# A two-layer YOCO decoder with mLSTM, differential attention and MLP blocks

A Trainium2 kernel in Tile, and a series of changes to it. Each change is traced through the code, then its result is given.

The kernel runs adaptive norms, an mLSTM layer, a differential-attention layer and two MLPs over 1024 tokens and 1024 features. Matmul weights arrive by DMA from the sync queue into the nine slots of `wp`, and `split` makes a rounded high part on ScalarE and a remainder on VectorE, so that `mm3` forms each product from three F32R matmuls. In `mlp`, seven of the eight hidden groups use a seven-product 2×2 scheme: `quad_out` builds the moving operands from squared Relu outputs, `pair_load` builds the stationary combinations, and `down` adds the products into `xt`; the last group uses plain `gemm`. Scratch tiles share tag `"s"` of the `np_` pool, and a slot is free again only after the last reader of its tile. The scheduler orders engines by the recorded reads and writes of each tile.

## The inputs

The reference program's inputs, by name, type and shape:

~~~text
x: float32 [1, 1024, 1024]
c: float32 [1, 1024]
positions: int32 [1, 1024]
ada_w: float32 [2, 1024, 6144]
ada_b: float32 [2, 6144]
norm_mix_g: float32 [2, 1024]
norm_mlp_g: float32 [2, 1024]
mlp_w_up: float32 [2, 1024, 4096]
mlp_w_down: float32 [2, 4096, 1024]
mlstm_w_in: float32 [1, 1024, 3080]
mlstm_b_gates: float32 [1, 2, 4]
mlstm_head_g: float32 [1, 1024]
mlstm_w_out: float32 [1, 1024, 1024]
kv_norm_g: float32 [1024]
kv_ada_w: float32 [1024, 2048]
kv_ada_b: float32 [2048]
kv_w: float32 [1024, 2048]
diff_w_q: float32 [1, 1024, 1024]
diff_lambda: float32 [1, 4, 64]
diff_subln_g: float32 [1, 128]
diff_w_out: float32 [1, 1024, 1024]
final_norm_g: float32 [1024]
~~~

## The kernel

This version passes the check below. Parts that the changes do not touch are left out, as marked.

~~~python
import math
from contextlib import ExitStack
import concourse.bass as bass
import concourse.tile as tile
from concourse import mybir
from concourse._compat import with_exitstack
F32 = mybir.dt.float32
F32R = mybir.dt.float32r
I32 = mybir.dt.int32
AF = mybir.ActivationFunctionType
ALU = mybir.AluOpType
AX = mybir.AxisListType
PSUM = bass.MemoryType.PSUM
DRAM = bass.MemoryType.DRAM
P = 128
T = 1024
D = 1024
NB = D // P
HT = 512
AH, DK, DV = 4, 128, 256
VW = DV + 2
NC = T // P
BH, BD, BV = 8, 64, 128
FN = 4
FG = 8
FFG = (FN,) * FG
PSEQ = ((0, 1), (0, 2), (0, 5), (0, 6), (1, 1), (0, 7), (1, 5), (0, 3), (1, 6), (0, 4), (1, 2), (2, 1), (1, 7), (2, 5),
        (1, 3), (2, 6), (1, 4), (2, 2), (3, 1), (2, 7), (3, 5), (2, 3), (3, 6), (2, 4), (3, 2), (3, 7), (3, 3), (3, 4))
AHEAD, LAG, FULL, FILL0 = 2, 2, 5, 3
CUT = 256
LSZ = (2, 2, 1, 3)
QKORD = (2, 3, 4, 0, 1, 5, 6, 7)
QKPASS = ((((0, 0), (0, 1), (0, 2)), (3, 4)), (((0, 3), (0, 4)), ()), (((1, 0), (1, 1), (1, 2)), ()),
# ... lines 34 to 36 left out
LN_EXP = "natural_log_exp_and_others"
NG = 2 * AH
EPS = 1e-6
SUB_EPS = 1e-5
LAM_INIT = 0.8 - 0.6 * math.exp(-0.3 * (2 - 1))
BIG = 1e30
V_ADAB, V_KVB, V_NMIX, V_NMLP, V_KVN, V_FIN, V_HEAD, V_SUB, V_FREQ = 0, 96, 112, 128, 144, 152, 160, 168, 169
NVEC = 170
C_ID, C_TRI, C_LO, C_HI, C_LAST, C_CAUS, C_NEG = range(7)
NCST = 7
CK = 1
@with_exitstack
def tile_yoco(ctx: ExitStack, tc: tile.TileContext, x, c, pos, cst, vec, bg, lp, ada,
              w_in, w_v0, w_v, w_o, w_mo, w_kv, w_vb, w_q, w_do, w_up, w_dn, out):
    nc = tc.nc
    pe, act, dve, sp = nc.tensor, nc.scalar, nc.vector, nc.sync
    cp = ctx.enter_context(tc.tile_pool(name="cp", bufs=1))
    wp = ctx.enter_context(tc.tile_pool(name="wp", bufs=9))
    dr = ctx.enter_context(tc.tile_pool(name="dr", bufs=1, space=DRAM))
    pools = {}
    def gps():
        return pools["g"].tile([P, HT], F32, tag="g", name="gps")
    def nps():
        return pools["n"].tile([P, HT], F32, tag="n", name="nps")
    def ctile(shape, name, dt=F32):
        return cp.tile(shape, dt, tag=name, name=name)
    def f32(ap):
        return ap.bitcast(F32)
    silp = ExitStack()
    sil = silp.enter_context(tc.tile_pool(name="silp", bufs=1, side="right")).tile([P, D], F32, tag="sil", name="sil")
# ... lines 67 to 80 left out
    tdr = dr.tile([2, 8, T], F32, tag="tdr", name="tdr")
    xdr = dr.tile([P, 2, NB, HT], F32, tag="xdr", name="xdr")
    kdr = dr.tile([2, 2 * BH, BD, T], F32, tag="kdr", name="kdr")
    qdr = dr.tile([2 * BH, 2, BD, T], F32, tag="qdr", name="qdr")
    odr = dr.tile([2, BH, 2, P, HT], F32, tag="odr", name="odr")
    rdr = dr.tile([2, HT], F32, tag="rdr", name="rdr")
    vdr = dr.tile([BH, P, NC, BV], F32, tag="vdr", name="vdr")
    def silu(dst, src, tmp):
        last = act.activation(tmp, src, AF.Sigmoid)
        with tc.issue_after(last.ins):
            act.preload_act_table_set(LN_EXP)
        dve.tensor_tensor(out=dst, in0=src, in1=tmp, op=ALU.mult)
    stmp = wp.tile([P, D], F32, tag="w", name="stmp")
    silu(sil, sil, stmp)
    first = ExitStack()
    ap0 = first.enter_context(tc.tile_pool(name="ap0", bufs=7))
    def rotary_tables():
        with ExitStack() as ph:
            rp = ph.enter_context(tc.tile_pool(name="rp", bufs=1))
            w = T // 16
            pi = rp.tile([P, w], I32, tag="pi", name="pi")
            sp.dma_start(out=pi, in_=pos.rearrange("(c t) -> c t", t=w).partition_broadcast(8))
            ang = rp.tile([P, w], F32, tag="ang", name="ang")
            cos = rp.tile([P, w], F32, tag="cos", name="cos")
            sin = rp.tile([P, w], F32, tag="sin", name="sin")
            dve.tensor_copy(out=ang, in_=pi)
            dve.tensor_scalar(out=ang, in0=ang, scalar1=vc[:, V_FREQ:V_FREQ + 1], scalar2=None, op0=ALU.mult)
            MAGIC = 12582912.0
# ... lines 109 to 126 left out
    def ada_bias(n):
        dve.tensor_tensor(out=mod[:, n - 7:n + 1], in0=mod[:, n - 7:n + 1],
                          in1=vc[:, V_ADAB + n - 7:V_ADAB + n + 1], op=ALU.add)
    def ada_tile(n):
        r = wp.tile([P, D], F32, tag="w", name="adar")
        sp.dma_start(out=r, in_=ada[n])
        dve.tensor_tensor_reduce(r, r, sil, 1.0, 0.0, ALU.mult, ALU.add, mod[:, n:n + 1])
    pend = [n for n in range(16, 48)] + [n for n in range(96, 112)] + [n for n in range(48, 96)]
    def bgwork(k=1):
        for _ in range(k):
            if pend:
                n = pend.pop(0)
                ada_tile(n)
                if n % 8 == 7:
                    ada_bias(n)
    def mcol(l, which, nb):
        return mod[:, l * 48 + which * 8 + nb:l * 48 + which * 8 + nb + 1]
    def scale_cols(slot, sc0, g0):
        dve.scalar_tensor_tensor(acol[:, slot, :], mod[:, sc0:sc0 + 8], 1.0, vc[:, g0:g0 + 8], ALU.add, ALU.mult)
    def split(ph, pl, src):
        act.copy(out=ph, in_=src)
        dve.tensor_tensor(out=pl, in0=src, in1=f32(ph), op=ALU.subtract)
    def wload(src, shape, nbg=1, pool=None):
        r = wp.tile(shape, F32, tag="w", name="wraw")
        sp.dma_start(out=r, in_=src)
        h = (pool or wp).tile(shape, F32R, tag="w", name="wh")
        l = (pool or wp).tile(shape, F32R, tag="w", name="wl")
        split(h, l, r)
        bgwork(nbg)
        return h, l
    def mm3(ps, wh, wl, a, b, first, last, more=False):
        pe.matmul(ps, lhsT=wh, rhs=a, start=first, stop=False, skip_group_check=more)
        pe.matmul(ps, lhsT=wh, rhs=b, start=False, stop=False, skip_group_check=more)
        pe.matmul(ps, lhsT=wl, rhs=a, start=False, stop=last, skip_group_check=more)
    def cut(t, part, k):
        if isinstance(part, int):
            return t[:, part, k]
        half, c0, c1 = part
        return t[:, half, k, c0:c1]
    def cut1(t, part):
        return t if isinstance(part, int) else t[:, 0:part[2] - part[1]]
    def cuta(part):
        return acc[part] if isinstance(part, int) else acc[part[0]][:, part[1]:part[2]]
    def yhk(part, k):
        return cut(yh, part, k)
    def ylk(part, k):
        return cut(yl, part, k)
    def gemm(srcs, nk, ah, al, consume, nbg=1, halves=(0, 1), first=2, hooks=None,
             after=None, joint=None, sizes=None):
        sizes = list(sizes or [first])
# ... lines 177 to 179 left out
        def load(g):
            return [wload(srcs[i], [P, nk, P], nbg) for i in g]
        nxt = load(groups[0])
        for gi, g in enumerate(groups):
# ... lines 184 to 195 left out
            for pi, cells in enumerate(passes):
# ... lines 197 to 203 left out
                for h in halves:
# ... lines 205 to 207 left out
                    if idx:
                        consume(g[idx[0]], h, [held.pop((h, i)) for i in idx])
                        if after and idx[-1] == n - 1 and (gi, h) in after:
                            after[gi, h]()
    def token_steps(src, w, consume, nbg=1, hook=None):
        ws = [wload(src[j], [P, 4, w], nbg) for j in range(2)]
        for tb in range(NC):
# ... lines 215 to 224 left out
            if tb == 3 and hook:
                hook()
    def token_major(*args, **kw):
        for _ in token_steps(*args, **kw):
            pass
    added, rings = [None], []
    def sumsq(np_, src, part, first):
        a = cuta(part)
        if first:
            act.activation(a, src, AF.Square)
        else:
            s = cut1(np_.tile([P, HT], F32, tag="s", name="sq"), part)
            act.activation(s, src, AF.Square)
            added[0] = dve.tensor_tensor(out=a, in0=a, in1=s, op=ALU.add)
    def rstd_of(np_, part, ps=None):
        if ps is None:
            ps = cut1(nps(), part)
            pe.matmul(ps, lhsT=one, rhs=cuta(part), start=True, stop=True)
        v = cut1(np_.tile([P, HT], F32, tag="s", name="nv"), part)
        q = cut1(np_.tile([P, HT], F32, tag="s", name="nq"), part)
        half, c0, c1 = (part, 0, HT) if isinstance(part, int) else part
        if np_ in rings:
            r = np_.tile([P, HT], F32, tag="s", name="rb")[:, 0:c1 - c0]
        else:
            r = np_.tile([P, HT], F32, tag=f"rb{half}{c0}", name="rb", bufs=1)[:, 0:c1 - c0]
        act.activation(r, ps, AF.Ln, bias=epsc, scale=1.0 / D)
        act.activation(r, r, AF.Exp, scale=-0.5)
        act.activation(q, r, AF.Square)
        dve.tensor_scalar(out=v, in0=ps, scalar1=1.0 / D, scalar2=EPS, op0=ALU.mult, op1=ALU.add)
        dve.scalar_tensor_tensor(v, q, -0.5, v, ALU.mult, ALU.mult)
        dve.scalar_tensor_tensor(r, v, 1.5, r, ALU.add, ALU.mult)
        return r
    def modulate1(np_, xt, rb, half, k, a, b):
        z = np_.tile([P, HT], F32, tag="s", name="z")
        dve.scalar_tensor_tensor(z, xt[:, half, k], a, rb, ALU.mult, ALU.mult)
        act.activation(yh[:, half, k], z, AF.Identity, bias=b)
        dve.scalar_tensor_tensor(yl[:, half, k], z, b, f32(yh[:, half, k]), ALU.add, ALU.subtract)
    def modulate(np_, xt, rb, half, slot, shift):
        for k in range(NB):
            modulate1(np_, xt, rb, half, k, acol[:, slot, k:k + 1], shift(k))
    def rstd_small(lp2, d1, n):
        r = lp2.tile([P, n], F32, tag="r", name="r")
        w2 = lp2.tile([P, n], F32, tag="w2", name="w2")
        act.activation(r, d1, AF.Ln)
        act.activation(r, r, AF.Exp, scale=-0.5)
        dve.tensor_tensor(out=w2, in0=r, in1=r, op=ALU.mult)
        dve.scalar_tensor_tensor(w2, w2, -0.5, d1, ALU.mult, ALU.mult)
        dve.scalar_tensor_tensor(r, w2, 1.5, r, ALU.add, ALU.mult)
        return r
    def load_x(xt, src):
        for half in range(2):
            for k in range(0, NB, 4):
                sp.dma_start(out=xt[:, half, k:k + 4], in_=src[:, half, k:k + 4])
    start = ExitStack()
    xp = start.enter_context(tc.tile_pool(name="xp", bufs=1, side="right"))
    np_ = start.enter_context(tc.tile_pool(name="np0", bufs=3, side="right"))
    prep = start.enter_context(tc.tile_pool(name="prep", bufs=4, side="right"))
    pools["g"] = start.enter_context(tc.tile_pool(name="pg0", bufs=6, space=PSUM))
    pools["n"] = start.enter_context(tc.tile_pool(name="pn0", bufs=2, space=PSUM))
    xt = xp.tile([P, 2, NB, HT], F32, tag="x", name="x")
    with first:
        def ada_pair(k):
            for n in (k, 8 + k):
                r = ap0.tile([P, D], F32, tag="r", name="adar")
# ... lines 289 to 298 left out
        acc[1] = ap0.tile([P, HT], F32, tag="acc", name="acc", bufs=1)
        def norm0(half):
            ps = nps()
            for k in range(NB):
                q = ap0.tile([P, HT], F32, tag="q", name="sq", bufs=4)
                act.activation(q, xt[:, half, k], AF.Square)
                if half == 0:
                    pe.matmul(ps, lhsT=one, rhs=q, start=k == 0, stop=k == NB - 1)
                elif k:
                    nc.gpsimd.tensor_tensor(out=acc[1], in0=q0 if k == 1 else acc[1], in1=q, op=ALU.add)
                else:
                    q0 = q
            return rstd_of(np_, half, ps if half == 0 else None)
        def mod0(half, k):
            modulate1(np_, xt, rbs[half], half, k, acol[:, 0, k:k + 1], mod[:, k:k + 1])
        def load_half(half):
            for k in range(0, NB, 4):
                sp.dma_start(out=xt[:, half, k:k + 4], in_=x[:, half, k:k + 4])
# ... lines 317 to 336 left out
    mp = mps.enter_context(tc.tile_pool(name="mp", bufs=1))
    qT = mp.tile([P, AH, T], F32, tag="qT", name="qT")
    kT = mp.tile([P, AH, T], F32, tag="kT", name="kT")
    gt = mp.tile([P, NC, NG], F32, tag="gt", name="gt")
    bgt = mp.tile([P, NG], F32, tag="bgt", name="bgt")
    sp.dma_start(out=bgt, in_=bg.partition_broadcast(P))
    with start:
        def qk_out(g, half, pss):
            for i, ps in enumerate(pss):
                nb = g + i
                if nb < AH:
                    o = act.copy(out=qT[:, nb, half * HT:half * HT + HT], in_=ps)
                else:
                    o = act.mul(out=kT[:, nb - AH, half * HT:half * HT + HT], in_=ps, mul=float(DK ** -0.5))
            gate.append(o)
# ... lines 352 to 366 left out
    vp = vps.enter_context(tc.tile_pool(name="vp", bufs=1, side="right"))
    va = vp.tile([P, NC, AH, VW], F32, tag="va", name="va")
    dve.memset(va[:, :, :, DV:], 1.0)
    def transposed(half, psum):
        for vb in range(NB):
            ps = psum(vb)
            h, v0 = vb // 2, (vb % 2) * P
            for q in range(4):
                pe.transpose(ps[:, q * P:(q + 1) * P], va[:, half * 4 + q, h, v0:v0 + P], ident)
            g = vc[:, V_HEAD + vb:V_HEAD + vb + 1]
            act.mul(out=yh[:, half, vb], in_=ps, mul=g)
            dve.scalar_tensor_tensor(yl[:, half, vb], ps, g, f32(yh[:, half, vb]), ALU.mult, ALU.subtract)
    with ExitStack() as ph:
        pools["g"] = ph.enter_context(tc.tile_pool(name="pg1", bufs=3, space=PSUM))
        pm = ph.enter_context(tc.tile_pool(name="pm", bufs=1, space=PSUM))
        cm = ph.enter_context(tc.tile_pool(name="cmp", bufs=1)).tile([P, C_NEG - CK, P], F32, tag="cm", name="cm")
        sp.dma_start(out=cm, in_=cst[:, CK:C_NEG])
        def v_out(h):
            off = NG if h == 0 else 0
            def f(tb, ps):
                act.copy(out=va[:, tb, h, 0:DV], in_=ps[:, off:])
                if h == 0:
                    dve.tensor_tensor(out=gt[:, tb], in0=ps[:, 0:NG], in1=bgt, op=ALU.add)
            return f
        token_major(w_v0, DV + NG, v_out(0))
        def small(name):
            return mp.tile([P, NC, AH], F32, tag=name, name=name)
# ... lines 394 to 408 left out
        def flat(t):
            return t.rearrange("p c h -> p (c h)")
        with ExitStack() as ph1:
            trp = ph1.enter_context(tc.tile_pool(name="tr", bufs=1))
            rows = trp.tile([AH, 3, T], F32, tag="rows", name="rows")
            for j, src in enumerate((ic, lf)):
                for half in range(2):
                    ps = pm.tile([P, HT], F32, tag="mb", name="rps")
# ... lines 417 to 420 left out
            ps = pm.tile([P, HT], F32, tag="mb", name="mps")
# ... lines 422 to 424 left out
        lp2 = ph.enter_context(tc.tile_pool(name="lp2", bufs=2))
        ps = pm.tile([P, HT], F32, tag="mb", name="mps")
# ... lines 427 to 440 left out
        def recurrence(h):
            C = None
            for half in range(2):
# ... lines 444 to 446 left out
                mb = pm.tile([P, 4, P], F32, tag="mb", name="mb")
                for q in range(4):
                    pe.transpose(mb[:, q], mm[:, half * 4 + q, h:h + 1].to_broadcast([P, P]), ident)
                wi = lp2.tile([P, 4, P], F32, tag="wi", name="wi")
                caus = cm[:, C_CAUS - CK:C_CAUS - CK + 1].to_broadcast([P, 4, P])
                dve.tensor_tensor(out=wi, in0=mb, in1=caus, op=ALU.add)
                qs = lp2.tile([P, 4, P], F32, tag="qs", name="qs")
# ... lines 454 to 460 left out
                sps = pm.tile([P, 4, P], F32, tag="s", name="sps")
# ... lines 462 to 464 left out
                kps = pm.tile([P, 4, P], F32, tag="k", name="kps")
                for q in range(4):
                    pe.transpose(kps[:, q], kT[:, h, tsl[q]], ident)
                kw = lp2.tile([P, 4, P], F32, tag="kw", name="kw")
                dve.tensor_tensor(out=kw, in0=kps, in1=wsx[:, chs, h].unsqueeze(2).to_broadcast([P, 4, P]), op=ALU.mult)
                ss = lp2.tile([P, 4], F32, tag="ss", name="ss")
                for q in range(4):
                    ch = half * 4 + q
                    ps = pm.tile([P, HT], F32, tag="h", name="hps")[:, :VW]
# ... lines 474 to 476 left out
                    if ch < NC - 1:
                        Cn = lp2.tile([P, VW], F32, tag="C", name="C")
                        st = pm.tile([P, HT], F32, tag="st", name="stps")[:, :VW]
# ... lines 480 to 484 left out
                        C = Cn
                    act.copy(out=va[:, ch, h], in_=ps)
                    jk = lp2.tile([P, DV], F32, tag="jk", name="jk", bufs=1)
                    act.activation(jk, va[:, ch, h, 0:DV], AF.Square, accum_out=ss[:, q:q + 1])
                den = va[:, chs, h, DV]
                d1 = lp2.tile([P, 4], F32, tag="d1", name="d1")
# ... lines 491 to 499 left out
        def o_out(h):
            def f(tb, ps):
                s = lp2.tile([P, DV], F32, tag="os", name="os")
                sig[0] = act.activation(s, ps, AF.Sigmoid)
                dve.tensor_tensor(out=va[:, tb, h, 0:DV], in0=va[:, tb, h, 0:DV], in1=s, op=ALU.mult)
            return f
# ... lines 506 to 510 left out
        def half0():
            tags = "mb", "s", "k", "h", "st"
            transposed(0, lambda vb: pm.tile([P, HT], F32, tag=tags[vb % 5], name="tps"))
# ... lines 514 to 518 left out
    def residual(np_, xt, gcol, norm):
        def f(g, part, pss):
            for i, ps in enumerate(pss):
                nb = g + i
                xs = cut(xt, part, nb)
                dve.scalar_tensor_tensor(xs, ps, gcol(nb), xs, ALU.mult, ALU.add)
                if norm:
                    sumsq(np_, xs, part, nb == 0)
        return f
    def mlp_norm(np_, l, xt, slot, half=0):
        def f():
            rb = rstd_of(np_, half)
            modulate(np_, xt, rb, half, slot, lambda k: mcol(l, 3, k))
        return f
    def mlp(np_, l, xt, slot, nbg, ends, args, before=None, tail=None, closing=()):
# ... lines 534 to 536 left out
        with ExitStack() as ph:
            hp = ph.enter_context(tc.tile_pool(name=f"hp{l}", bufs=1))
            bh = hp.tile([P, 3, 2, HT], F32R, tag="bh", name="bh")
            bl = hp.tile([P, 3, 2, HT], F32R, tag="bl", name="bl")
            th = hp.tile([P, 4, 2, HT], F32R, tag="th", name="th")
            tl = hp.tile([P, 4, 2, HT], F32R, tag="tl", name="tl")
            def scratch(name):
                return np_.tile([P, HT], F32, tag="s", name=name)
            def squared(ps):
                dst = scratch("b")
                act.activation(dst, ps, AF.Relu)
                act.activation(dst, dst, AF.Square)
                return dst
            def sub(out, a, b):
                dve.tensor_tensor(out=out, in0=a, in1=b, op=ALU.subtract)
            quads = {}
            def quad_out(f, half, ps):
                j, q = f // 2, quads.setdefault(f // 2, {})
                q[f % 2, half] = squared(ps)
                def keep(hs, ls, i, src):
                    split(hs[:, i, j], ls[:, i, j], src)
                if (0, 0) in q and (0, 1) in q and "t1" not in q:
                    q["t1"] = scratch("t1")
                    sub(q["t1"], q[0, 1], q[0, 0])
                    keep(th, tl, 0, q["t1"])
                if (0, 0) in q and (1, 0) in q and "v" not in q:
                    q["v"] = scratch("v")
                    sub(q["v"], q[1, 0], q[0, 0])
                    keep(bh, bl, 0, q[0, 0])
                    keep(bh, bl, 1, q[1, 0])
                if (1, 1) in q:
                    b22, t1, t3, v = q[1, 1], q["t1"], q[0, 1], q["v"]
                    sub(t1, b22, t1)
                    keep(th, tl, 1, t1)
                    sub(t3, b22, t3)
                    sub(v, v, t3)
                    keep(th, tl, 2, t3)
                    keep(bh, bl, 2, b22)
                    keep(th, tl, 3, v)
                    del quads[j]
            def pair_load(src):
                e = wp.tile([P, 2, 4, P], F32, tag="w", name="e")
                m = wp.tile([P, 2, 3, P], F32, tag="w", name="m")
                sp.dma_start(out=e[:, :, 0:2], in_=src[0])
                sp.dma_start(out=m[:, :, 0:2], in_=src[1])
                dve.tensor_tensor(out=m[:, :, 2], in0=e[:, :, 0], in1=m[:, :, 0], op=ALU.subtract)
                dve.tensor_tensor(out=e[:, :, 2], in0=m[:, :, 0], in1=m[:, :, 1], op=ALU.add)
                dve.tensor_tensor(out=e[:, :, 3], in0=e[:, :, 2], in1=e[:, :, 0], op=ALU.subtract)
                dve.tensor_tensor(out=m[:, :, 0], in0=e[:, :, 1], in1=e[:, :, 3], op=ALU.subtract)
                eh = wp.tile([P, 2, 4, P], F32R, tag="w", name="eh")
                el = wp.tile([P, 2, 4, P], F32R, tag="w", name="el")
                split(eh, el, e)
                lh = wp.tile([P, 2, 3, P], F32R, tag="w", name="lh")
                ll = wp.tile([P, 2, 3, P], F32R, tag="w", name="ll")
                split(lh, ll, m)
                return {1: (eh, el, 0), 2: (eh, el, 1), 5: (eh, el, 2), 6: (eh, el, 3),
                        3: (lh, ll, 0), 4: (lh, ll, 1), 7: (lh, ll, 2)}
            moving = {1: (bh, bl, 0), 2: (bh, bl, 1), 3: (bh, bl, 2), 4: (th, tl, 3), 5: (th, tl, 0), 6: (th, tl, 1),
                      7: (th, tl, 2)}
            def down(pairs, ready):
                banks = {}
                def add(ps, half, nb):
                    xs = xt[:, int(half), nb]
                    dve.scalar_tensor_tensor(xs, ps, mcol(l, 5, nb), xs, ALU.mult, ALU.add)
                for i, p in PSEQ:
                    if p == 1:
                        if i + 1 < 4:
                            pairs[i + 1] = pairs[i + 1]()
                        else:
                            ready()
                    c = {1: "X", 6: "X", 7: "X", 4: "X", 5: "Y", 3: "Y", 2: "Z"}[p]
                    fresh = (i, c) not in banks
                    if fresh:
                        banks[i, c] = gps()
                    ps = banks[i, c]
                    wh, wl, wi = pairs[i][p]
                    hh, hl, hi = moving[p]
                    for k in range(2):
                        mm3(ps, wh[:, k, wi], wl[:, k, wi], hh[:, hi, k], hl[:, hi, k], fresh and k == 0,
                            k == 1, not fresh)
                    add(ps, p in (6, 7, 5, 3), 2 * i + (p in (7, 4, 5)))
            def dn_src(gi, nb, pat, **kw):
                b = ((gi * NB) + nb) * P * P * FN
                return w_dn[l, b:b + P * P * FN].rearrange(pat, p=P, **kw)
            def group_up(gi, w0, upto, after):
                ws = {0: w0}
                for cells, ahead in upto:
                    if ahead is not None and ahead < FN:
                        ws[ahead] = wload(w_up[l, FN * gi + ahead], [P, NB, P], nbg)
                    elif ahead is not None:
                        nxt = after()
                    pss = [gps() for _ in cells]
                    for k in range(NB):
                        for (f, half), ps in zip(cells, pss):
                            mm3(ps, ws[f][0][:, k], ws[f][1][:, k], yhk(half, k), ylk(half, k), k == 0, k == NB - 1)
                    for (f, half), ps in zip(cells, pss):
                        yield f, half, ps
                yield nxt
# ... lines 635 to 639 left out
            for gi in range(FG - 1):
                srcs = [[dn_src(gi, 2 * i + j, "(p q r c) -> p q r c", q=2, r=2) for j in range(2)] for i in range(4)]
                for got in group_up(gi, w0, steady if gi else first, lambda: pair_load(srcs[0])):
                    if isinstance(got, dict):
                        pairs = [got] + [lambda i=i: pair_load(srcs[i]) for i in range(1, 4)]
                    else:
                        quad_out(*got)
                nxt = []
                down(pairs, lambda: nxt.append(wload(w_up[l, FN * (gi + 1)], [P, NB, P], nbg and nbg + 1)))
                w0 = nxt[0]
            hh = hp.tile([P, 2, FN, HT], F32R, tag="th", name="hh")
            hl = hp.tile([P, 2, FN, HT], F32R, tag="tl", name="hl")
            sums = hp.tile([P, 2, HT], F32, tag="bh", name="sums")
            acc[:] = [sums[:, 0], sums[:, 1]]
            srcs = [dn_src(FG - 1, nb, "(p k c) -> p k c", k=FN) for nb in range(NB)]
            gi = FG - 1
            for got in group_up(gi, w0, steady, lambda: None):
                if got is None:
                    continue
                f, half, ps = got
                r = scratch("r")
                act.activation(r, ps, AF.Relu)
                act.activation(hh[:, half, f], r, AF.Square)
                dve.tensor_tensor(out=r, in0=r, in1=r, op=ALU.mult)
                sub(hl[:, half, f], r, f32(hh[:, half, f]))
            if before:
                before()
            res = residual(np_, xt, lambda nb: mcol(l, 5, nb), True)
            for parts in ends:
                gemm(srcs, FN, lambda part, k: cut(hh, part, k), lambda part, k: cut(hl, part, k), res,
                     0, parts, **args.get(parts, {}))
            if tail:
                tail()
    def resident(ph, name):
        xp = ph.enter_context(tc.tile_pool(name="xp" + name, bufs=1))
        np_ = ph.enter_context(tc.tile_pool(name="np" + name, bufs=6))
        pools["g"] = ph.enter_context(tc.tile_pool(name="pg" + name, bufs=7, space=PSUM))
        pools["n"] = ph.enter_context(tc.tile_pool(name="pn" + name, bufs=1, space=PSUM))
        rings.append(np_)
        return xp.tile([P, 2, NB, HT], F32, tag="x", name="x"), np_
    l0 = ExitStack()
    xt, np_ = resident(l0, "1")
    def project0(half, hooks):
        gemm([w_mo[n] for n in range(8)], NB, yhk, ylk, residual(np_, xt, lambda nb: mcol(0, 2, nb), True), 0, (half,),
             hooks=hooks)
    accs = ExitStack()
    def new_acc(pool):
        acc[:] = [pool.tile([P, HT], F32, tag=f"acc{h}", name="acc") for h in range(2)]
    new_acc(accs.enter_context(tc.tile_pool(name="acc0", bufs=1, side="right")))
    load_x(xt, x)
    project0(0, {1: lambda: transposed(1, lambda vb: gps())})
    scale_cols(1, 32, V_NMLP)
    project0(1, {1: mlp_norm(np_, 0, xt, 1)})
    def q_norm(half):
        def f():
            rb = rstd_of(np_, half)
            sp.dma_start(out=rdr[half:half + 1], in_=rb[0:1])
            modulate(np_, xt, rb, half, 3, lambda k: mcol(1, 0, k))
            sp.dma_start(out=xdr[:, half], in_=xt[:, half])
        return f
    mlp(np_, 0, xt, 1, 2, ((0,), (1,)), {(1,): dict(hooks={1: q_norm(0)})}, lambda: scale_cols(3, 48 + 8, V_NMIX + 8),
        q_norm(1), (accs, vps))
    assert not pend
    silp.close()
    rps = ExitStack()
    scr = rps.enter_context(tc.tile_pool(name="scr", bufs=2, side="right"))
    cos = scr.tile([P, T], F32, tag="cos", name="cos", bufs=1)
    sin = scr.tile([P, T], F32, tag="sin", name="sin", bufs=1)
    for j, t in enumerate((cos, sin)):
        sp.dma_start(out=t, in_=tdr[j].partition_broadcast(16))
    def rope_out(dst, scale):
        def f(g, half, pss):
            g = QKORD[g]
            tsl = slice(half * HT, half * HT + HT)
            def store(nb, src, sc):
                h = scr.tile([P, HT], F32R, tag="sh", name="sh")
                l = scr.tile([P, HT], F32R, tag="sl", name="sl")
                if sc != 1.0:
                    act.mul(out=h, in_=src, mul=sc)
                    dve.scalar_tensor_tensor(l, src, sc, f32(h), ALU.mult, ALU.subtract)
                else:
                    split(h, l, src)
                for s, t in ((0, h), (1, l)):
                    sp.dma_start(out=dst(s)[:, nb * 8:nb * 8 + 8, tsl], in_=f32(t))
            if g == 0:
                a, b = pss[:2]
                r1 = scr.tile([P, HT], F32, tag="r1", name="r1", bufs=1)
                r2 = scr.tile([P, HT], F32, tag="r2", name="r2", bufs=1)
                t = scr.tile([P, HT], F32, tag="t", name="t", bufs=1)
                dve.tensor_tensor(out=r1, in0=a, in1=cos[:, tsl], op=ALU.mult)
                dve.tensor_tensor(out=t, in0=b, in1=sin[:, tsl], op=ALU.mult)
                dve.tensor_tensor(out=r1, in0=r1, in1=t, op=ALU.subtract)
                dve.tensor_tensor(out=r2, in0=b, in1=cos[:, tsl], op=ALU.mult)
                dve.tensor_tensor(out=t, in0=a, in1=sin[:, tsl], op=ALU.mult)
                dve.tensor_tensor(out=r2, in0=r2, in1=t, op=ALU.add)
                store(0, r1, scale)
                store(1, r2, scale)
                assert len(pss) == 2
            else:
                for i, ps in enumerate(pss):
                    store(g + i, ps, scale)
        return f
    def v_store(cc, scr):
        def f(tb, ps):
            v = scr.tile([P, 2, BV], F32, tag="sv", name="sv")
            act.copy(out=v, in_=ps.rearrange("p (h v) -> p h v", h=2))
            for j in range(2):
                sp.dma_start(out=vdr[2 * cc + j, :, tb], in_=v[:, j])
        return f
    q_out = rope_out(lambda s: qdr[:, s], float(BD ** -0.5))
    scale_cols(2, 104, V_KVN)
    kvn = [scr.tile([P, HT], F32, tag=f"kvn{half}", name="kvn", bufs=1) for half in range(2)]
    for half in range(2):
        sp.dma_start(out=kvn[half], in_=rdr[half].partition_broadcast(P))
    def kv_norm(half):
        return lambda: modulate(np_, xt, kvn[half], half, 2, lambda k: mod[:, 96 + k:97 + k])
    gemm([w_q[n] for n in QKORD], NB, yhk, ylk, q_out, first=3, joint=1,
         after={(3, 0): kv_norm(0), (3, 1): kv_norm(1)})
# ... lines 758 to 762 left out
    new_acc(accs.enter_context(tc.tile_pool(name="acc1", bufs=1, side="right")))
    nlam = ctile([P, 1], "nlam")
    gsub = ctile([P, 1], "gsub")
    with ExitStack() as ph:
        lamp = ph.enter_context(tc.tile_pool(name="lamp", bufs=1))
        lpt = lamp.tile([P, 4, BD], F32, tag="lpt", name="lpt")
        sp.dma_start(out=lpt, in_=lp.partition_broadcast(P))
        lam = lamp.tile([P, 2], F32, tag="lam", name="lam")
# ... lines 771 to 777 left out
    with ExitStack() as ph:
        kp = ph.enter_context(tc.tile_pool(name="kp", bufs=2))
        ap_ = ph.enter_context(tc.tile_pool(name="ap", bufs=2))
        psc = ph.enter_context(tc.tile_pool(name="psc", bufs=2, space=PSUM))
        pt = ph.enter_context(tc.tile_pool(name="pt", bufs=2, space=PSUM))
        pools["g"] = ph.enter_context(tc.tile_pool(name="pf", bufs=2, space=PSUM))
        heads, units, lead = {}, {}, [None]
        identr = ap_.tile([P, P], F32R, tag="identr", name="identr", bufs=1)
        negr = ap_.tile([P, P], F32R, tag="negr", name="negr", bufs=1)
        neg = ap_.tile([P, P], F32, tag="neg", name="neg", bufs=1)
# ... lines 788 to 790 left out
        def load(h, b0, b1):
            ka, kb, qs = [], [], []
            qt, kt = slice(b0 * P, b1 * P), slice(0, b1 * P)
            for f in range(2):
                g = 2 * h + f
                a = kp.tile([P, T], F32R, tag=f"ka{f}", name="ka")
                b = kp.tile([P, T], F32R, tag=f"kb{f}", name="kb")
                q = kp.tile([P, T], F32R, tag=f"q{f}", name="q")
# ... lines 799 to 806 left out
        def load_v(h, b0, b1):
            heads[h]["v"] = kp.tile([P, NC, BV], F32, tag="v", name="v")
            sp.dma_start(out=heads[h]["v"][:, 0:b1], in_=vdr[h, :, 0:b1])
        def scores(h, qb):
            H = heads[h]
            n = qb + 1
            if ("ls", qb // 4) not in H:
                H["ls", qb // 4] = ap_.tile([P, 2, 4], F32, tag="ls", name="ls", bufs=6)
            ls, pp = H["ls", qb // 4], []
            both = psc.tile([P, 2, HT], F32, tag="sc", name="sc") if n <= 4 else None
            mx = ap_.tile([P, 2], F32, tag="mx", name="mx", bufs=4)
            for f in range(2):
                ps = both[:, f] if n <= 4 else psc.tile([P, T], F32, tag="sc", name="sc")
# ... lines 820 to 831 left out
            pf = [ap_.tile([P, T], F32, tag=f"p{f}", name="pf", bufs=AHEAD + 1 - f * (AHEAD - 1)) for f in range(2)]
# ... lines 833 to 836 left out
        def combine(h, qb):
            H = heads[h]
            n, j = qb + 1, qb % 4
            (p0, p1), ls = units.pop((h, qb))
            cc = ap_.tile([P, 1], F32, tag="cc", name="cc", bufs=4)
# ... lines 842 to 844 left out
            at = ap_.tile([P, NC, P], F32, tag="at", name="at")
            for k0 in range(0, n, 4):
                k1 = min(n, k0 + 4)
                ps = pt.tile([P, 4, P], F32, tag="tp", name="tps")
# ... lines 849 to 852 left out
        def values(h, qb):
            H = heads[h]
            n, j = qb + 1, qb % 4
            at, ls = units.pop((h, qb))
            if ("o", qb // 4) not in H:
                H["o", qb // 4] = ap_.tile([P, 4, BV], F32, tag="o32", name="o32", bufs=3), ap_.tile(
# ... lines 859 to 864 left out
            sq = ap_.tile([P, BV], F32, tag="sq", name="sq")
# ... lines 866 to 868 left out
        def subnorm(direct, h, half, o32, ss, ls):
            v = ap_.tile([P, 4], F32, tag="v", name="v")
# ... lines 871 to 874 left out
            ps = pt.tile([P, HT], F32, tag="tp", name="rps")
# ... lines 876 to 881 left out
            oh = ap_.tile([P, HT], F32R, tag="ot", name="oh", bufs=2)
            ol = ap_.tile([P, HT], F32R, tag="ot", name="ol", bufs=2)
# ... lines 884 to 887 left out
        def reload(half, h):
            for j, t in enumerate((yh, yl)):
                sp.dma_start(out=f32(t[:, half, h]), in_=odr[half, h, j])
        def chunks():
            for cc in range(1, 4):
                yield from token_steps(w_vb[cc], 256, v_store(cc, ap_))
        def project_a():
            nxt = wload(w_do[0], [P, NB, P], 0)
            for nb in range(NB):
                wh, wl = nxt
                xs = ap_.tile([P, HT], F32, tag="ot", name="xs", bufs=2)
# ... lines 899 to 908 left out
                else:
                    s = ap_.tile([P, HT], F32, tag="ot", name="xq", bufs=2)
# ... lines 911 to 924 left out
        def goal(i):
            for (i0, g0), (i1, g1) in zip(due, due[1:]):
                if i0 <= i <= i1:
                    return g0 + (g1 - g0) * (i - i0) // (i1 - i0)
            return due[-1][1]
# ... lines 930 to 975 left out
    with ExitStack() as ph:
# ... lines 977 to 979 left out
        gemm([w_do[n] for n in range(8)], NB, yhk, ylk, residual(np_, xt, lambda nb: mcol(1, 2, nb), True), 0,
             (1,), hooks={1: mlp_norm(np_, 1, xt, 4)})
        def scaled(part, rb):
            half, c0, c1 = (part, 0, HT) if isinstance(part, int) else part
            for k in range(NB):
                xs = cut(xt, part, k)
                dve.scalar_tensor_tensor(xs, xs, vc[:, V_FIN + k:V_FIN + k + 1], rb, ALU.mult, ALU.mult)
                if k % 2:
                    sp.dma_start(out=out[:, half, k - 1:k + 1, c0:c1], in_=cut(xt, part, slice(k - 1, k + 1)))
        ends = (1, 0, CUT), (1, CUT, HT)
        rbs = []
        def finish():
            with tc.issue_after(added[0].ins):
                rbs.append(rstd_of(np_, ends[1]))
                for part, rb in zip(ends, rbs):
                    scaled(part, rb)
        mlp(np_, 1, xt, 4, 0, ((0,), ends), {ends: dict(
            hooks={1: lambda: scaled(0, rstd_of(np_, 0))}, sizes=LSZ,
            after={(len(LSZ) - 1, ends[0]): lambda: rbs.append(rstd_of(np_, ends[0]))})}, tail=finish,
            closing=(accs,))
def _layout(inputs):
    import numpy as np
    a = {k: np.asarray(v) for k, v in inputs.items()}
    f = np.float32
    o = {}
    def cont(v):
        return np.ascontiguousarray(v)
    def station(w):
        n = w.shape[1] // P
        return cont(w.reshape(NB, P, n, P).transpose(2, 1, 0, 3))
    def moving(w, cols):
        n = w.shape[1] // cols
        return cont(w.reshape(2, 4, P, n, cols).transpose(3, 0, 2, 1, 4))
    def col(v):
        return v.reshape(-1, P).T
    o["x"] = cont(a["x"][0].reshape(2, HT, NB, P).transpose(3, 0, 2, 1))
    o["c"] = cont(a["c"][0])
    o["pos"] = cont(a["positions"][0])
    i = np.arange(P)
    s, t = i[:, None], i[None, :]
    cst = np.zeros((P, NCST, P), f)
    cst[:, C_ID] = np.eye(P)
    cst[:, C_TRI] = np.where((s >= 64) & (s <= t), 1.0, 0.0) - np.where((s < 64) & (t < s), 1.0, 0.0)
    cst[:, C_LO] = s < 64
    cst[:, C_HI] = s >= 64
    cst[:, C_LAST] = s == P - 1
    cst[:, C_CAUS] = np.where(s <= t, 0.0, BIG)
    cst[:, C_NEG] = np.where(t <= s, 0.0, -BIG)
    o["cst"] = cst
    freq = np.power(f(500000.0), -np.arange(0, 16, 2, dtype=f) / f(16), dtype=f)
    freq[6:] = np.nextafter(freq[6:], f(0))
    vec = [col(a["ada_b"].reshape(-1)), col(a["kv_ada_b"]), col(a["norm_mix_g"].reshape(-1)),
           col(a["norm_mlp_g"].reshape(-1)), col(a["kv_norm_g"]), col(a["final_norm_g"]),
           col(a["mlstm_head_g"][0]), col(a["diff_subln_g"][0]), freq[i // 16][:, None]]
    o["vec"] = cont(np.concatenate(vec, axis=1))
    o["bg"] = cont(a["mlstm_b_gates"][0].reshape(-1))
    o["lp"] = cont(a["diff_lambda"][0])
    aw = np.concatenate([a["ada_w"][0].T, a["ada_w"][1].T, a["kv_ada_w"].T], axis=0).reshape(112, P, D)
    o["ada"] = cont(aw)
    w = a["mlstm_w_in"][0]
    o["w_in"] = station(w[:, 0:1024])
    o["w_v0"] = moving(np.concatenate([w[:, 3072:3080], w[:, 1024:1280]], axis=1), DV + NG)[0]
    o["w_v"] = moving(w[:, 1280:2048], DV)
    o["w_o"] = moving(w[:, 2048:3072], DV)
    o["w_mo"] = station(a["mlstm_w_out"][0])
    def rotated(w):
        return w.reshape(D, 2 * BH, 8, 8).transpose(0, 2, 1, 3).reshape(D, D)
    kw = a["kv_w"]
    o["w_kv"] = station(rotated(kw[:, 0:1024]))
    o["w_vb"] = moving(kw[:, 1024:], 256)
    o["w_q"] = station(rotated(a["diff_w_q"][0]))
    o["w_do"] = station(a["diff_w_out"][0])
    o["w_up"] = np.stack([station(a["mlp_w_up"][l]) for l in range(2)])
    dn = []
    for l in range(2):
        r, parts = 0, []
        for n in FFG:
            g = a["mlp_w_down"][l][r * P:(r + n) * P].reshape(n, P, NB, P).transpose(2, 1, 0, 3)
            parts.append(g.reshape(-1))
            r += n
        dn.append(np.concatenate(parts))
    o["w_dn"] = np.stack(dn)
    return o
_INS = ["x", "c", "pos", "cst", "vec", "bg", "lp", "ada", "w_in", "w_v0", "w_v", "w_o", "w_mo", "w_kv", "w_vb",
        "w_q", "w_do", "w_up", "w_dn"]
_OUT = (P, 2, NB, HT)
def kernel(**inputs):
    import numpy as np
    import concourse.bacc as _bacc
    from concourse.bass_utils import run_bass_kernel_spmd as _run
# ... lines 1070 to 1072 left out
    for name in _INS:
        v = np.ascontiguousarray(laid[name])
        arrays[f"in_{name}_dram"] = v
        args.append(nc.dram_tensor(f"in_{name}_dram", v.shape, mybir.dt.from_np(v.dtype), kind="ExternalInput").ap())
    args.append(nc.dram_tensor("out_0_dram", _OUT, F32, kind="ExternalOutput").ap())
# ... lines 1078 to 1080 left out
    got = r.results[0]["out_0_dram"]
    return np.ascontiguousarray(got.transpose(1, 3, 2, 0)).reshape(1, T, D)
~~~

## The check

Each version is built for the chip and then run in the instruction-level simulator with its race detector on. The run must end, and the outputs must be finite and agree with the reference within bounds. A version can fail by a data race (a PSUM bank conflict among them), a semaphore race, a deadlock, NaN or inf, wrong values, a read of memory that it has not written, or a refusal by the build. The simulator fills memory that was never written with NaN and refuses most reads of bytes that still belong to an earlier tile. Tile gives a tile its slot at its first write; tiles of one tag take their slots in the order in which the code first writes them, while other ready work may be reordered; a deadlock over slots is found when the kernel is built.

## Change 1, to the kernel above

~~~diff
--- before.py
+++ after.py
@@ -575,22 +575,22 @@
                     keep(th, tl, 3, v)
                     del quads[j]
             def pair_load(src):
-                e = wp.tile([P, 2, 4, P], F32, tag="w", name="e")
-                m = wp.tile([P, 2, 3, P], F32, tag="w", name="m")
-                sp.dma_start(out=e[:, :, 0:2], in_=src[0])
-                sp.dma_start(out=m[:, :, 0:2], in_=src[1])
-                dve.tensor_tensor(out=m[:, :, 2], in0=e[:, :, 0], in1=m[:, :, 0], op=ALU.subtract)
-                dve.tensor_tensor(out=e[:, :, 2], in0=m[:, :, 0], in1=m[:, :, 1], op=ALU.add)
-                dve.tensor_tensor(out=e[:, :, 3], in0=e[:, :, 2], in1=e[:, :, 0], op=ALU.subtract)
-                dve.tensor_tensor(out=m[:, :, 0], in0=e[:, :, 1], in1=e[:, :, 3], op=ALU.subtract)
-                eh = wp.tile([P, 2, 4, P], F32R, tag="w", name="eh")
-                el = wp.tile([P, 2, 4, P], F32R, tag="w", name="el")
+                e = wp.tile([P, 4, 2, P], F32, tag="w", name="e")
+                m = wp.tile([P, 3, 2, P], F32, tag="w", name="m")
+                sp.dma_start(out=e[:, 0:3], in_=src[:, 0:3])
+                sp.dma_start(out=m[:, 0], in_=src[:, 3])
+                dve.tensor_tensor(out=m[:, 1], in0=e[:, 0], in1=e[:, 2], op=ALU.subtract)
+                dve.tensor_tensor(out=e[:, 2], in0=e[:, 2], in1=m[:, 0], op=ALU.add)
+                sub(e[:, 3], e[:, 2], e[:, 0])
+                sub(m[:, 2], e[:, 1], e[:, 3])
+                eh = wp.tile([P, 4, 2, P], F32R, tag="w", name="eh")
+                el = wp.tile([P, 4, 2, P], F32R, tag="w", name="el")
                 split(eh, el, e)
-                lh = wp.tile([P, 2, 3, P], F32R, tag="w", name="lh")
-                ll = wp.tile([P, 2, 3, P], F32R, tag="w", name="ll")
+                lh = wp.tile([P, 3, 2, P], F32R, tag="w", name="lh")
+                ll = wp.tile([P, 3, 2, P], F32R, tag="w", name="ll")
                 split(lh, ll, m)
                 return {1: (eh, el, 0), 2: (eh, el, 1), 5: (eh, el, 2), 6: (eh, el, 3),
-                        3: (lh, ll, 0), 4: (lh, ll, 1), 7: (lh, ll, 2)}
+                        4: (lh, ll, 0), 7: (lh, ll, 1), 3: (lh, ll, 2)}
             moving = {1: (bh, bl, 0), 2: (bh, bl, 1), 3: (bh, bl, 2), 4: (th, tl, 3), 5: (th, tl, 0), 6: (th, tl, 1),
                       7: (th, tl, 2)}
             def down(pairs, ready):
@@ -612,12 +612,10 @@
                     wh, wl, wi = pairs[i][p]
                     hh, hl, hi = moving[p]
                     for k in range(2):
-                        mm3(ps, wh[:, k, wi], wl[:, k, wi], hh[:, hi, k], hl[:, hi, k], fresh and k == 0,
+                        mm3(ps, wh[:, wi, k], wl[:, wi, k], hh[:, hi, k], hl[:, hi, k], fresh and k == 0,
                             k == 1, not fresh)
                     add(ps, p in (6, 7, 5, 3), 2 * i + (p in (7, 4, 5)))
-            def dn_src(gi, nb, pat, **kw):
-                b = ((gi * NB) + nb) * P * P * FN
-                return w_dn[l, b:b + P * P * FN].rearrange(pat, p=P, **kw)
+            D4 = P * P * FN * 2
             def group_up(gi, w0, upto, after):
                 ws = {0: w0}
                 for cells, ahead in upto:
@@ -638,7 +636,8 @@
                 ((2, 1),), None), (((3, 0),), 4), (((3, 1),), None)
             w0 = wload(w_up[l, 0], [P, NB, P], 0)
             for gi in range(FG - 1):
-                srcs = [[dn_src(gi, 2 * i + j, "(p q r c) -> p q r c", q=2, r=2) for j in range(2)] for i in range(4)]
+                srcs = [w_dn[l, (gi * 4 + i) * D4:(gi * 4 + i + 1) * D4].rearrange("(p s k c) -> p s k c", p=P, s=4, k=2)
+                        for i in range(4)]
                 for got in group_up(gi, w0, steady if gi else first, lambda: pair_load(srcs[0])):
                     if isinstance(got, dict):
                         pairs = [got] + [lambda i=i: pair_load(srcs[i]) for i in range(1, 4)]
@@ -651,7 +650,8 @@
             hl = hp.tile([P, 2, FN, HT], F32R, tag="tl", name="hl")
             sums = hp.tile([P, 2, HT], F32, tag="bh", name="sums")
             acc[:] = [sums[:, 0], sums[:, 1]]
-            srcs = [dn_src(FG - 1, nb, "(p k c) -> p k c", k=FN) for nb in range(NB)]
+            srcs = [w_dn[l, ((FG - 1) * 8 + nb) * P * P * FN:((FG - 1) * 8 + nb + 1) * P * P * FN].rearrange(
+                "(p k c) -> p k c", p=P, k=FN) for nb in range(NB)]
             gi = FG - 1
             for got in group_up(gi, w0, steady, lambda: None):
                 if got is None:
@@ -1052,11 +1052,12 @@
     o["w_up"] = np.stack([station(a["mlp_w_up"][l]) for l in range(2)])
     dn = []
     for l in range(2):
-        r, parts = 0, []
-        for n in FFG:
-            g = a["mlp_w_down"][l][r * P:(r + n) * P].reshape(n, P, NB, P).transpose(2, 1, 0, 3)
-            parts.append(g.reshape(-1))
-            r += n
+        w, parts = a["mlp_w_down"][l].reshape(FG, 2, 2, P, 4, 2, P), []
+        for g in range(FG - 1):
+            b = w[g].transpose(3, 1, 4, 2, 0, 5)
+            for i in range(4):
+                parts += [np.stack([b[i, 0, 0], b[i, 1, 0], b[i, 0, 1], b[i, 1, 1]], axis=1).reshape(-1)]
+        parts.append(w[FG - 1].reshape(FN, P, NB, P).transpose(2, 1, 0, 3).reshape(-1))
         dn.append(np.concatenate(parts))
     o["w_dn"] = np.stack(dn)
     return o
~~~

The change stores each pair's four `w_dn` blocks together in `_layout`, loads them with two DMAs in `pair_load`, and reorders the axes and slots of `e`, `m` and their split copies. Two things are to be checked: whether the block order stacked in `_layout` agrees with the slots and keys `pair_load` returns, and whether `e[:, 2]` is read into `m[:, 1]` before it is overwritten.

`w` has, after the group, the axes q, r, row, i, j, column. `w[g].transpose(3, 1, 4, 2, 0, 5)` makes `b[i, r, j]` a [row, q, column] block, and the stack orders the slots (r, j) as (0,0), (1,0), (0,1), (1,1). One pair has 128·4·2·128 = 131072 elements, which is `D4`, and the last group starts at 28·131072 = 56·65536. So `e[:, 0:3]` holds the first three blocks and `m[:, 0]` holds (1,1).

Keys 1, 2 and 4 are (0,0), (1,0) and (1,1). Key 7 is (0,0) − (0,1), key 5 is (0,1) + (1,1), key 6 is key 5 − (0,0), and key 3 is (1,0) − key 6. The old four lines gave these same values, and `wh[:, wi, k]` follows the new axes.

The first `dve.tensor_tensor` reads `e[:, 2]` into `m[:, 1]`; the next one overwrites `e[:, 2]`. Both run on VectorE, whose queue the Trainium skill's PSUM page calls strict FIFO, and the scheduler tracks the write after the read. `m[:, 1]` therefore uses the loaded (0,1).

Verdict: it passes the check.

Result: the version passed the check.

## Change 2, on top of change 1

~~~diff
--- before.py
+++ after.py
@@ -23,7 +23,6 @@
 BH, BD, BV = 8, 64, 128
 FN = 4
 FG = 8
-FFG = (FN,) * FG
 PSEQ = ((0, 1), (0, 2), (0, 5), (0, 6), (1, 1), (0, 7), (1, 5), (0, 3), (1, 6), (0, 4), (1, 2), (2, 1), (1, 7), (2, 5),
         (1, 3), (2, 6), (1, 4), (2, 2), (3, 1), (2, 7), (3, 5), (2, 3), (3, 6), (2, 4), (3, 2), (3, 7), (3, 3), (3, 4))
 AHEAD, LAG, FULL, FILL0 = 2, 2, 5, 3
@@ -657,7 +656,7 @@
                 if got is None:
                     continue
                 f, half, ps = got
-                r = scratch("r")
+                r = f32(hl)[:, half, f]
                 act.activation(r, ps, AF.Relu)
                 act.activation(hh[:, half, f], r, AF.Square)
                 dve.tensor_tensor(out=r, in0=r, in1=r, op=ALU.mult)
@@ -672,10 +671,9 @@
                 tail()
     def resident(ph, name):
         xp = ph.enter_context(tc.tile_pool(name="xp" + name, bufs=1))
-        np_ = ph.enter_context(tc.tile_pool(name="np" + name, bufs=6))
+        np_ = ph.enter_context(tc.tile_pool(name="np" + name, bufs=4))
         pools["g"] = ph.enter_context(tc.tile_pool(name="pg" + name, bufs=7, space=PSUM))
         pools["n"] = ph.enter_context(tc.tile_pool(name="pn" + name, bufs=1, space=PSUM))
-        rings.append(np_)
         return xp.tile([P, 2, NB, HT], F32, tag="x", name="x"), np_
     l0 = ExitStack()
     xt, np_ = resident(l0, "1")
~~~

The change computes the last group's `r` inside `hl`, cuts the `np_` pool from six buffers to four, stops adding it to `rings`, and deletes `FFG`. Two things are to be checked: whether `r` in `hl[:, half, f]` keeps its value until `sub` has read it in place, and whether four slots of tag `"s"` cover all scratch tiles `quad_out` keeps live at once.

`r` is now `f32(hl)[:, half, f]`. The Relu writes it, `AF.Square` reads it, the product squares it in place, and `sub` reads it while writing the same elements; tracked accesses keep that order, so its value survives.

`squared`, `t1` and `v` share tag `"s"`, now four slots. `q[0, 0]` lives until `t1` and `v` have read it; `q[0, 1]`, `t1` and `v` live until cell (1, 1). The pass list ends with (2,1), (3,0), (3,1): the squares of (2,0), (2,1), (3,0) plus `t1` hold four, and `v` is fifth. A (2,0) square taken before (0,1), with (1,0) done too, stops `t1` of f = 0 already: it, `q[0, 0]`, `q[0, 1]` and `v` hold four.

Each holder awaits that write or a tile behind it. `th` stays unfinished, `down` stops, two pairs' `eh`, `el`, `lh`, `ll` plus one `e` fill the nine `"w"` slots, and `m` waits too.

Verdict: it deadlocks.

Result: the version deadlocked.

~~~text
DeadlockException: Deadlock detected!
Tile t1_4493 (needed by I-4494, InstTensorTensor from kernel.py::550) is waiting for a slot of tag 's' of pool 'np1' (bufs=4); all of that tag's slots are held by b_4351, b_4425, b_4490, v_4394.
Tile m_4680 (needed by I-4682, InstDMACopy from kernel.py::580) is waiting for a slot of tag 'w' of pool 'wp' (bufs=9); all of that tag's slots are held by e_4679, eh_4551, eh_4640, el_4552, el_4641, lh_4555, lh_4644, ll_4556, ll_4645.
If the tiles on a line above must be live at the same time, raise bufs= for their tag or give some of them another tag.
  line 1077, in kernel: with tile.TileContext(nc, schedule_with_timeline_sim=True) as tc:
~~~

## Change 3, to the kernel above

~~~diff
--- before.py
+++ after.py
@@ -1052,11 +1052,12 @@
     o["w_up"] = np.stack([station(a["mlp_w_up"][l]) for l in range(2)])
     dn = []
     for l in range(2):
-        r, parts = 0, []
-        for n in FFG:
-            g = a["mlp_w_down"][l][r * P:(r + n) * P].reshape(n, P, NB, P).transpose(2, 1, 0, 3)
-            parts.append(g.reshape(-1))
-            r += n
+        w, parts = a["mlp_w_down"][l].reshape(FG, 2, 2, P, 4, 2, P), []
+        for g in range(FG - 1):
+            b = w[g].transpose(3, 1, 4, 2, 0, 5)
+            for i in range(4):
+                parts += [np.stack([b[i, 0, 0], b[i, 1, 0], b[i, 0, 1], b[i, 1, 1]], axis=1).reshape(-1)]
+        parts.append(w[FG - 1].reshape(FN, P, NB, P).transpose(2, 1, 0, 3).reshape(-1))
         dn.append(np.concatenate(parts))
     o["w_dn"] = np.stack(dn)
     return o
~~~

The change rewrites how `_layout` packs `w_dn`, placing four stacked blocks per pair for every group but the last, and leaves the device code as it was. Two things are to be checked: whether the blocks that `dn_src` addresses with `"(p q r c)"` hold the weights `pair_load` expects, and whether the last group still starts and is ordered as its `"(p k c)"` view requires.

`_layout` now writes each pair as [row, slot, q, column]: 131072 elements, 1024 per row. `dn_src(gi, 2 * i + j, ...)` still cuts 65536 elements and gives each partition 512. Block 2i therefore spans rows 0 to 63, and partition p receives row p//2, slots 2(p % 2) and 2(p % 2) + 1. `pair_load` wants row p in partition p, with output block 2i in `e` and 2i + 1 in `m`.

Partition 1 of `e` instead gets row 0 of output block 2i + 1. Even partition 0 is wrong: `e[:, 0, 1]` should hold q = 0, r = 1 there and holds q = 1, r = 0.

Groups 0 to 6 take 28·131072 = 3670016 elements, which equals 56·65536, the start that `dn_src(FG - 1, 0, ...)` computes. That group is appended as block, row, k, column, as `"(p k c)"` reads it, so it is right.

The other seven groups multiply hidden activations by misplaced weights in both layers. All bytes read were written, so `add` puts finite but wrong sums into `xt`.

Verdict: it gives wrong values.

Result: the version gave wrong values.

~~~text
output 0 (1, 1024, 1024): relative error 1.287e+00 (under 2e-2 is asked for); farthest at (0, 43, 767): 20.521148681640625 for -12.300292015075684
~~~

## Change 4, to the kernel above

~~~diff
--- before.py
+++ after.py
@@ -579,10 +579,10 @@
                 m = wp.tile([P, 2, 3, P], F32, tag="w", name="m")
                 sp.dma_start(out=e[:, :, 0:2], in_=src[0])
                 sp.dma_start(out=m[:, :, 0:2], in_=src[1])
-                dve.tensor_tensor(out=m[:, :, 2], in0=e[:, :, 0], in1=m[:, :, 0], op=ALU.subtract)
-                dve.tensor_tensor(out=e[:, :, 2], in0=m[:, :, 0], in1=m[:, :, 1], op=ALU.add)
-                dve.tensor_tensor(out=e[:, :, 3], in0=e[:, :, 2], in1=e[:, :, 0], op=ALU.subtract)
-                dve.tensor_tensor(out=m[:, :, 0], in0=e[:, :, 1], in1=e[:, :, 3], op=ALU.subtract)
+                nc.gpsimd.tensor_tensor(out=m[:, :, 2], in0=e[:, :, 0], in1=m[:, :, 0], op=ALU.subtract)
+                nc.gpsimd.tensor_tensor(out=e[:, :, 2], in0=m[:, :, 0], in1=m[:, :, 1], op=ALU.add)
+                nc.gpsimd.tensor_tensor(out=e[:, :, 3], in0=e[:, :, 2], in1=e[:, :, 0], op=ALU.subtract)
+                nc.gpsimd.tensor_tensor(out=m[:, :, 0], in0=e[:, :, 1], in1=e[:, :, 3], op=ALU.subtract)
                 eh = wp.tile([P, 2, 4, P], F32R, tag="w", name="eh")
                 el = wp.tile([P, 2, 4, P], F32R, tag="w", name="el")
                 split(eh, el, e)
~~~

The change moves the four additions and subtractions in `pair_load` that form the combined weights from the vector engine to `nc.gpsimd`. Two things are to be checked: whether every operand of these operations lies in memory GpSimd can access, and whether the chain through `m[:, :, 2]`, `e[:, :, 2]`, `e[:, :, 3]` and `m[:, :, 0]` stays ordered after the DMAs and before both `split` calls.

`e` and `m` come from `wp`, opened by `tc.tile_pool(name="wp", bufs=9)` with no `space=`, so both lie in SBUF. The four operations name only these two F32 tiles. The Trainium skill's PSUM page bars GpSimd from PSUM; no operand here is there, and its GPSIMD page gives the elementwise path as fp32.

The two DMAs fill `e[:, :, 0:2]` and `m[:, :, 0:2]`. The first operation reads `m[:, :, 0]`, the second reads it again and writes `e[:, :, 2]`, the third makes `e[:, :, 3]`, and the fourth reads that and overwrites `m[:, :, 0]`. The scheduler records these accesses and keeps each operation after the DMAs whose data it reads, conflicting operations in the order written, and those that write a tile before `act.copy` and the subtract of that tile's `split`. Each Q7 core serves the same 16 partitions in all four, so no value crosses cores.

The first writes of `e` and `m` remain DMAs, and `eh`, `el`, `lh`, `ll` are still first written by `split`, so the order of `"w"` slots is unchanged. The F32R operands are still produced by ScalarE and VectorE.

Verdict: it passes the check.

Result: the version passed the check.

## Change 5, to the kernel above

~~~diff
--- before.py
+++ after.py
@@ -672,10 +672,9 @@
                 tail()
     def resident(ph, name):
         xp = ph.enter_context(tc.tile_pool(name="xp" + name, bufs=1))
-        np_ = ph.enter_context(tc.tile_pool(name="np" + name, bufs=6))
+        np_ = ph.enter_context(tc.tile_pool(name="np" + name, bufs=4))
         pools["g"] = ph.enter_context(tc.tile_pool(name="pg" + name, bufs=7, space=PSUM))
         pools["n"] = ph.enter_context(tc.tile_pool(name="pn" + name, bufs=1, space=PSUM))
-        rings.append(np_)
         return xp.tile([P, 2, NB, HT], F32, tag="x", name="x"), np_
     l0 = ExitStack()
     xt, np_ = resident(l0, "1")
@@ -690,11 +689,11 @@
     project0(0, {1: lambda: transposed(1, lambda vb: gps())})
     scale_cols(1, 32, V_NMLP)
     project0(1, {1: mlp_norm(np_, 0, xt, 1)})
+    kvn = {}
     def q_norm(half):
         def f():
-            rb = rstd_of(np_, half)
-            sp.dma_start(out=rdr[half:half + 1], in_=rb[0:1])
-            modulate(np_, xt, rb, half, 3, lambda k: mcol(1, 0, k))
+            kvn[half] = rstd_of(np_, half)
+            modulate(np_, xt, kvn[half], half, 3, lambda k: mcol(1, 0, k))
             sp.dma_start(out=xdr[:, half], in_=xt[:, half])
         return f
     mlp(np_, 0, xt, 1, 2, ((0,), (1,)), {(1,): dict(hooks={1: q_norm(0)})}, lambda: scale_cols(3, 48 + 8, V_NMIX + 8),
~~~

The change cuts the `np_` pool from six buffers to four, drops it from `rings`, and makes `q_norm` keep its result in a `kvn` dictionary instead of storing a row to `rdr`. Two things are to be checked: whether four slots of tag `"s"` cover the tiles `quad_out` holds live, and whether `rdr` is written before the later loads into `kvn[half]` read it.

`quad_out` takes its squares, `t1` and `v` from tag `"s"` of `np1`, now four slots. A square at (0,0) stays until `t1` and `v` have both read it; the square at (0,1), `t1` and `v` stay until (1,1) arrives. The printed end of the pass list is (2,1), (3,0), (3,1), and the `gi` loop runs it whether it is `first` or `steady`. There the squares of (2,0), (2,1), (3,0) and `t1` fill four slots and `v` needs a fifth. If (1,0) and (2,0) come before (0,1), the square of (2,0), `q[0, 0]`, `q[0, 1]` and `v` fill them sooner and `t1` of f = 0 waits.

The holders' remaining readers are that blocked subtract or steps behind it, so no slot returns. `down` then lacks `th`; two pairs keep eight split tiles, the next `e` is ninth in `wp`, and `m` waits.

The store `sp.dma_start(out=rdr[half:half + 1], in_=rb[0:1])` is gone while the later loads still read `rdr[half]`, so `q_norm` no longer supplies their rows. That is a second fault; the slots already stop the build.

Verdict: it deadlocks.

Result: the version deadlocked.

~~~text
DeadlockException: Deadlock detected!
Tile t1_4493 (needed by I-4494, InstTensorTensor from kernel.py::551) is waiting for a slot of tag 's' of pool 'np1' (bufs=4); all of that tag's slots are held by b_4351, b_4425, b_4490, v_4394.
Tile m_4680 (needed by I-4682, InstDMACopy from kernel.py::581) is waiting for a slot of tag 'w' of pool 'wp' (bufs=9); all of that tag's slots are held by e_4679, eh_4551, eh_4640, el_4552, el_4641, lh_4555, lh_4644, ll_4556, ll_4645.
If the tiles on a line above must be live at the same time, raise bufs= for their tag or give some of them another tag.
  line 1077, in kernel: with tile.TileContext(nc, schedule_with_timeline_sim=True) as tc:
~~~
